# A change to a kernel

A Trainium2 kernel in raw Bass. Each change is traced through the code before it is run; then its result is given, and at the end why.

## The inputs

From the reference program:

~~~python
D_MODEL = 2048
BATCH = 1
SEQ = 256
DEPTH = 2
CHUNK = 64
MIX_A = D_MODEL
MIX_B = D_MODEL
MIX = MIX_A + MIX_B
H_A = 8
DV_A = MIX_A // H_A
DK_A = DV_A // 2
QK_A = H_A * DK_A
H_B = 8
DB = MIX_B // H_B
CONV_W = 4
LRU_C = 8.0
EPS = 1e-6
SEG_SIZES = [2 * QK_A, MIX_A, MIX_A, MIX_A, H_A, H_A, MIX_B, MIX_B]
SPLIT_AT = [int(s) for s in np.cumsum(SEG_SIZES)[:-1]]
N_IN = int(sum(SEG_SIZES))
DEPTH_2 = 4
N_MIXERS = 3
HEAD_DIM = 128
MIX_WIDTH = (3 * D_MODEL) // 4
MIX_HEADS = MIX_WIDTH // HEAD_DIM
MEM_WIDTH = D_MODEL // 4
MEM_HEADS = MEM_WIDTH // HEAD_DIM
BRANCH_WIDTH = MIX_WIDTH + MEM_WIDTH
N_MEM = 256
GMLP_GROUP = 128
Q_BLOCK = 128
DIFF_HEAD_DIM = HEAD_DIM // 2
REL_BUCKETS = 32
REL_MAX_DIST = 128
NEG = -1e30
A_IN = 2 * MIX_WIDTH + MEM_WIDTH + BRANCH_WIDTH
B_IN = 3 * MIX_WIDTH + MIX_HEADS + MEM_WIDTH + BRANCH_WIDTH
C_IN = 3 * MIX_WIDTH + MEM_WIDTH + BRANCH_WIDTH
N_A = (DEPTH_2 + 2) // 3
N_B = (DEPTH_2 + 1) // 3
N_C = DEPTH_2 // 3
def setup_inputs(seed=0):
    out = dict(first_inputs(seed))
    for name, value in second_inputs(seed + 1).items():
        if name != "x":
            out[name + "_2"] = value
    return out
def setup_inputs(seed=0):
    import zlib
    import numpy as np
    out = dict(_drawn_inputs(seed))
    spreads = {}
    factors = {'i_bias': 8.0,
     'head_norm_g': 4.263,
     'b_a': 8.0,
     'b_x': 8.0,
     'mem_norm_g_2': 8.0,
     'mem_q_norm_g_2': 8.0,
     'mem_k_norm_g_2': 8.0,
     'a_ln_g_2': 5.253,
     'a_ln_b_2': 8.0,
     'b_q_norm_g_2': 8.0,
     'b_k_norm_g_2': 8.0,
     'c_q_norm_g_2': 8.0,
     'c_k_norm_g_2': 7.994,
     'c_subln_g_2': 8.0}
    for name, (base, spread) in spreads.items():
        noise = np.random.default_rng([zlib.crc32(name.encode()), seed]).standard_normal(out[name].shape)
        drawn = base * np.exp(spread * noise) if base else spread * noise
        out[name] = __import__('jax').numpy.asarray(drawn.astype(out[name].dtype))
    for name, factor in factors.items():
        out[name] = (out[name] * factor).astype(out[name].dtype)
    return out
~~~

## The kernel

This version passes the check below. Parts that the changes do not touch are left out, as marked.

~~~python
from contextlib import ExitStack
import concourse.bass as bass
import numpy as np
from concourse import mybir
F32 = mybir.dt.float32
F32R = mybir.dt.float32r
ALU = mybir.AluOpType
ACT = mybir.ActivationFunctionType
AX = mybir.AxisListType
P = 128
D = 2048
S = 256
KT = D // P
CH = 512
NB = 8
KB = KT // NB
RING = 4
LEAD = 3
FIRST = 2
MEM_AT = (0, 2, 4, 6)
TBC = 16
EPS = 1e-6
HA = 8
DV = 256
COL_QK, COL_V, COL_O, COL_ZA = 0, 2048, 4096, 6144
COL_G = 8192
COL_XB = 8208
COL_ZB = 10256
MIXW = 1536
MH = 12
NG, HG, QC, LB, LW, BA, BX, LM = 0, 16, 32, 96, 112, 176, 192, 208
NPAR = 224
NG2, FGN, MQ, MK_, BQ, BK, CQ, CK, CS = 0, 64, 80, 84, 88, 89, 90, 91, 92
NPAR2 = 93
C_ID, C_TRI, C_CAUSAL, C_BLK, C_BMUL, C_ONE = 0, 128, 384, 768, 1152, 1280
N_CONST = C_ONE + 1
def bucket_onehot():
    oh = np.zeros((32, 384), np.float32)
    first = BUCKET_FIRST
    for r in range(383):
        rel = r - 255
        n = abs(rel)
        b = n if n < 8 else 8 + sum(n >= f for f in first)
        oh[(16 if rel > 0 else 0) + b, r] = 1.0
    return oh
BUCKET_FIRST = (12, 16, 23, 32, 46, 64, 91)
# ... lines 47 to 60 left out
    def __init__(self, kind, *, l=0, j=0, h=0, hh=0, m=0, p=0, i=0, a=0, r=0, w=0, grp=0,
                 src=None, dst=None, ready=None, kt0=0, gain=None, rs=None, sub=0, store=None, hn=None,
                 taps=0, bias=0, g=None, two=False, cols=0, weights=None, xt=None, chunk=None, mode=None,
                 bank=None, gives=None, at=None, pt=None, ms=None, to=None, form=None, par=0, emptied=None,
                 order=None, times=None):
        self.kind = kind
        self.l, self.j, self.h, self.hh, self.m, self.p = l, j, h, hh, m, p
        self.i, self.a, self.r, self.w, self.grp = i, a, r, w, grp
        self.src, self.ready, self.dst, self.kt0, self.gain, self.store = src, ready, dst, kt0, gain, store
        self.rs, self.sub, self.taps, self.bias, self.to = rs, sub, taps, bias, to
        self.two, self.cols, self.weights = two, cols, weights
        self.hn, self.g, self.xt, self.chunk, self.at, self.pt, self.ms = hn, g, xt, chunk, at, pt, ms
        self.mode, self.bank, self.gives = mode, bank, gives
        self.times = times
        self.form, self.par, self.emptied, self.order = form, par, emptied, order
BANKS = {
# ... lines 77 to 80 left out
    "sv": {"sc": "sv_out", "nm": "sv_out"}, "params": {"tr": "par_out"}, "tbias": {"nm": "tb_out"},
    "wst": {"tr": "ws_out"},
}
EMPTIED = {"hn": "hn_out", "vt": "vt_out", "cq": "cq_x", "cx": "cx_x", "mv": "mv_out", "to": "to_out",
           "gt": "gt_out", "zb": "zb_out", "ge": "ge_x", "ox": "ox_out"}
TIMES = {"tp_pe": 2, "tp_hi": 2, "tp_lo": 2, "ge_o": 2, "ge_x": 2, "ge_y": 2, "ge_t": 2}
class Plan:
    def __init__(self):
        self.slots = []
        self.at = {}
        self.chunks = 0
        self.blocks = 0
        self.emptier = [None, None]
    def here(self):
        return len(self.slots)
    def piece(self, slot, kind, **kw):
        p = Piece(kind, **kw)
        self.at.setdefault(slot, []).append(p)
        return p
    def empty(self, n):
        self.slots += [None] * n
    def chunk(self, weights, form, src, kind, need=None, order=None, **kw):
        par = self.chunks % 2
        c = Piece("chunk", weights=weights, form=form, src=src, par=par, emptied=self.emptier[par],
                  order=order or range(NB))
        self.chunks += 1
        for i in range(NB):
            self.slots.append((c, i, self.blocks, (need or {}).get(i)))
            self.blocks += 1
        c.done = self.blocks
        e = self.piece(self.here(), kind, chunk=c, **kw)
        self.emptier[par] = (EMPTIED[kind], e)
        return e
    def pair(self, a, b, ends, need=None):
        cs = []
        for weights, form, src, kind, kw in (a, b):
            par = self.chunks % 2
            cs.append(Piece("chunk", weights=weights, form=form, src=src, par=par, emptied=self.emptier[par],
                            order=kw.pop("order", None) or range(NB)))
            self.chunks += 1
        out, start = [], 0
        for end in ends:
            for c, (_, _, _, kind, kw) in zip(cs, (a, b)):
                for i in range(start, end):
                    self.slots.append((c, i, self.blocks, (need or {}).get(i) if c is cs[0] else None))
                    self.blocks += 1
                if end == NB:
                    c.done = self.blocks
                    e = self.piece(self.here(), kind, chunk=c, **kw)
                    self.emptier[c.par] = (EMPTIED[kind], e)
                    out.append((e, self.here()))
            start = end
        return out
    def close(self):
        self.empty(max(self.at) + 1 - self.here())
        count, last, holder, used = {}, {}, {}, {}
# ... lines 137 to 153 left out
def make_plan():
    pl = Plan()
    def tp(slot, src, ready, dst, kt0, gain):
        return pl.piece(slot, "tp", src=src, ready=ready, dst=dst, kt0=kt0, gain=gain)
    def tiles(pieces, signal="tp_lo", where=(0, 2, 4, 6)):
        if signal == "tp_lo":
            return {i + h: (signal, p, h) for i, p in zip(where, pieces) for h in range(2)}
        return {i: (signal, p) for i, p in zip(where, pieces)}
    def gate_rows(slot, two):
        pl.piece(slot, "gates_row", two=two)
        for r in range(2):
            pl.piece(slot + 1 + r, "gates_ser", two=two, r=r)
        pl.piece(slot + 3, "gates_sum", two=two)
        if two:
            pl.piece(slot + 4, "gates_exp")
# ... lines 169 to 182 left out
    xt = []
# ... lines 184 to 195 left out
                     ("par", NG + 4 * i, 1)))
    for l in range(2):
        base = pl.here()
        pl.piece(base + 1, "rs", dst="x")
        pl.piece(base + 4, "rx")
        for j in range(4):
            pl.chunk(("w_in", l, COL_QK + CH * j, 0), "feat", "u", "cq", need=tiles(xt) if j == 0 else None)
            for r in range(2):
                pl.piece(pl.here() + 1 + r, "conv", to="cq", r=r, l=l, taps=QC + 4 * j)
            pl.piece(pl.here() + 3, "cqs", j=j)
        pl.piece(base + 33, "gates_w", cols=16, weights=("w_in", l, COL_G))
        g = pl.piece(base + 36, "gates_mm", xt=xt[3])
        pl.piece(base + 39, "gates_in", g=g, l=l, two=True)
# ... lines 209 to 216 left out
            for hh in range(2):
                ms = pl.piece(s + 1 + 2 * hh, "ms", l=l, h=2 * p + hh)
                pl.piece(s + 2 + 2 * hh, "mo", ms=ms, l=l, h=2 * p + hh, hh=hh)
            mf = pl.piece(s + 5, "mf", l=l, p=p)
            ya.append(tp(s + 8, "o", ("mf_out", mf), "y", 4 * p, ("par", l * NPAR + HG + 4 * p, 1)))
        def lru_in(p):
            pl.chunk(("w_in", l, COL_XB + CH * p, 0), "feat", "u", "cx")
            for r in range(2):
                pl.piece(pl.here() + 1 + r, "conv", to="cx", r=r, l=l, taps=LW + 4 * p, bias=LB + 4 * p)
            c = pl.here() + 1
            if p == 0:
                c += 3
            for w in range(2):
                pl.piece(c + 3 + w, "lgate", l=l, p=p, w=w)
            pl.piece(c + 5, "lru", l=l, p=p)
            pl.piece(c + 6, "lri", l=l, p=p)
            pl.piece(c + 7, "lra", l=l, p=p)
            pl.piece(c + 8, "lrt", l=l, p=p)
            pl.piece(c + 9, "lrs", l=l, p=p)
        def lru_gate(p):
            pl.chunk(("w_in", l, COL_ZB + CH * p, 0), "feat", "u", "zb")
            pl.piece(pl.here() + 4, "lrz", l=l, p=p)
            lr.append(pl.piece(pl.here() + 5, "lry", l=l, p=p))
        pl.piece(pl.here() + 5, "load_wax", l=l, p=0)
        lru_in(0)
        for j in range(4):
            pl.chunk(("w_out", l, CH * j, 0), "tok", "y", "ox", j=j, store=False,
# ... lines 244 to 250 left out
        xt = []
# ... lines 252 to 266 left out
    for i in range(4):
        kind = "ABCA"[i]
        w_in = {"A": ("a_w_in_2", i // 3), "B": ("b_w_in_2", 0), "C": ("c_w_in_2", 0)}[kind]
# ... lines 270 to 273 left out
        need = tiles(xt)
        def gate(grp):
            pl.chunk(w_in + (col_g + CH * grp, 0), "tok", "u", "gt")
        def queries(col, sub, gain, dst, need=None):
            hn = pl.chunk(w_in + (col, 0), "tok", "u", "hn", need=need, rs="x", sub=sub)
            pl.piece(pl.here() + 3, "qt", hn=hn, gain=gain, dst=dst, store=None)
# ... lines 280 to 337 left out
        need = tiles([ts[0], ts[1], tm, ts[2]])
        order = [0, 1, 2, 3, 6, 7, 4, 5]
        xt = []
# ... lines 341 to 351 left out
    return pl.close()
def log1p_poly(x, s, s2, acc, step, parts=(0, 1, 2)):
    def run(v):
        if 0 in parts:
# ... lines 356 to 365 left out
        step(v.scalar_tensor_tensor(out=acc, in0=acc, scalar=1.0, in1=s, op0=ALU.add, op1=ALU.mult))
        step(v.tensor_scalar(acc, acc, 2.0, None, ALU.mult))
    return run
def program(nc, A, out):
    pl = make_plan()
    V, SC_E, T, G = nc.vector, nc.scalar, nc.tensor, nc.gpsimd
    with ExitStack() as ctx:
        def sb(name, shape, dt=F32):
            return ctx.enter_context(nc.sbuf_tensor(name, shape, dt))
        def bank(name, n):
            return ctx.enter_context(nc.psum_tensor(name, [P, n, 512], F32))
        sems = {}
        def sem(name):
            if name not in sems:
                sems[name] = ctx.enter_context(nc.semaphore(name))
            return sems[name]
        RAW = sb("weights_raw", [P, RING, KB, CH])
        WH = sb("weights_hi", [P, RING, KB, CH], F32R)
        WL = sb("weights_lo", [P, RING, KB, CH], F32R)
        ACTS = {"u": (sb("u_hi", [P, KT, S], F32R), sb("u_lo", [P, KT, S], F32R)),
                "y": (sb("y_hi", [P, KT, S], F32R), sb("y_lo", [P, KT, S], F32R))}
        X = sb("x_rows", [P, 2, D])
        CST = sb("constants_sb", [P, N_CONST])
        PAR = sb("params_one", [P, 2 * NPAR])
        PAR2 = sb("params_two", [P, NPAR2])
        PARQ = sb("query_gains", [P, NPAR2])
        SM = sb("smalls", [P, 256])
        QKB = sb("qk_tiles", [P, 4096])
        W = sb("work", [P, 13824])
        ACC = bank("acc", 4)
        TR = bank("tr", 2)
        SCB = bank("sc", 1)
        NMB = bank("nm", 1)
        kvd = nc.dram_tensor("kv_scratch", [4, 2, P, 1024], F32).ap()
        tbd = nc.dram_tensor("bias_scratch", [MH, TBC, 384], F32).ap()
        def view(t, at, *dims):
            n = int(np.prod(dims))
            v = t[:, at:at + n]
            if len(dims) == 2:
                v = v.rearrange("p (a b) -> p a b", b=dims[1])
            if len(dims) == 3:
                v = v.rearrange("p (a b c) -> p a b c", b=dims[1], c=dims[2])
            return v
        ID = CST[:, C_ID:C_ID + P]
        ONE = CST[:, C_ONE:C_ONE + 1].to_broadcast([P, P])
        TZ = view(W, 0, 2, 512)
        SZ = view(W, 1024, 2, 512)
        O = view(W, 2048, 2, 512)
        JK = view(W, 3072, 512)
        VB4 = view(W, 3584, 2, 2, 257)
        TO = view(W, 4612, 2, 512)
        E = view(W, 5636, 384)
        PTM = view(W, 6020, 384)
        XP = view(W, 6404, 4, 259)
        CV = view(W, 7440, 4, 256)
        ZB = view(W, 8464, 4, 256)
        TRB = view(W, 9488, 4, 256)
        TIB = view(W, 10512, 4, 256)
        SQB = view(W, 11536, 4, 256)
        ZT = view(W, 12560, 4, 256)
        ROWS_L = view(W, 10512, 7, 256)
        WGR_L = view(W, 8464, KT, 16)
        QT = view(W, 3584, 4, 256)
        KTB = view(W, 4608, 4, 256)
        VB = view(W, 5632, 2, 512)
        WGR_B = view(W, 5632, KT, 16)
        WGH = ACTS["y"][0][:, 0:8].rearrange("p k (a b) -> p (k a) b", b=P)
        WGL = ACTS["y"][1][:, 0:8].rearrange("p k (a b) -> p (k a) b", b=P)
        SQ = view(W, 6656, 2, 512)
        NBUF = view(W, 7680, 2, 512)
        LBM = [view(W, 8704, 384), view(W, 12560, 384)]
        PB = [view(W, 9216, 512), view(W, 9728, 512)]
        PTB = view(W, 10240, 512)
        BT = [view(W, 10752, 256), view(W, 11008, 256)]
        BM = [view(W, 11264, 384), view(W, 11776, 384)]
        ROWS_B = view(W, 11776, 7, 256)
        TBV = view(W, 12560, 384)
        TBL = view(W, 12160, MH)
        OH = view(W, 12944, 384)
        LNG = view(W, 3584, MIXW)
        LNB = view(W, 5120, MIXW)
        UG = view(W, 4608, 2, 512)
        WS = view(W, 7680, MH, P)
        GX = [view(W, 9728, 512), TZ[:, 0]]
        GT = [view(W, 3072, 512), TZ[:, 1]]
        VG = view(W, 10752, 2, MIXW)
        WAX = view(QKB, 2048, 2, 4, 256)
        FG = view(QKB, 0, D)
        MK = view(QKB, 2048, 4, 256)
        MV = view(QKB, 3072, 2, 512)
        WT = view(QKB, 0, MH, P)
        BSR = view(QKB, 1536, P)
        BST = view(QKB, 1664, MH)
        DG = view(W, 5636, 2, P)
        DG_B = view(W, 9216, 2, P)
        RB = sb("rms_rows", [P, S])
        MGT = sb("mem_gains", [P, 16])
        MGR = view(W, 640, P)
        DECAY = sb("lru_decay", [P, 2, 16])
        at = [0]
        def small(n):
            at[0] += n
            return SM[:, at[0] - n:at[0]]
        SSQ = small(8)
        MS = small(2)
        RSTD = {"x": small(2), "m": small(2), "f": small(2)}
        HALF = {"x": small(2), "m": small(2), "f": small(2)}
        SS = small(16)
        PWH = small(16)
        TW = small(16)
        DEN = small(4)
        R4 = small(4)
        R2 = small(4)
        ST_FLAT = small(36)
        ST = ST_FLAT[:, 0:24].rearrange("p (a b) -> p a b", b=6)
        MVS = small(8).rearrange("p (a b) -> p a b", b=2)
        VV = small(4)
        PW4 = small(4)
        SC4 = small(4)
        GC = small(32)
        NMX = small(4)
        SMX = small(4)
        RR = small(4)
        NLAM = small(1)
        LAMS = small(2)
        MH_ = small(16)
        GB = small(6)
        def wait(eng, name, p):
            if isinstance(p, Piece):
                p = (p.n + 1) * TIMES.get(name, 1)
            if p:
                eng.wait_ge(sem(name), p)
        def ref(eng, r):
            if r is not None and len(r) == 3:
                half(eng, r[0], r[1], r[2])
            elif r is not None:
                wait(eng, r[0], r[1])
        def half(eng, name, p, h):
            eng.wait_ge(sem(name), 2 * p.n + h + 1)
        block = ctx.enter_context(nc.Block())
        def gate_cols(w, raw, cols):
            if cols == MH:
                return w[:, :, 0:MH], raw[:, :, 0:MH]
            return (w[:, :, 0:64].rearrange("p k (g c) -> p k g c", c=32)[:, :, :, 0:HA],
                    raw.rearrange("p k (g c) -> p k g c", c=HA))
        def w_rows(weights, row0, rows, cols):
            name, l, col = weights
            return A[name][l][row0:row0 + rows, col:col + cols]
        def done(p):
            return p.chunk.done
        def param(gain, k):
            if gain[0] == "mg":
                return MGT[:, gain[1] + k:gain[1] + k + 1]
            if gain[0] == "par":
                return PAR[:, gain[1] + k:gain[1] + k + 1]
            c = gain[1] + (k if gain[2] == 1 else 0)
            return PAR2[:, c:c + 1]
        def acc(p):
            return ACC[:, 2 * p.chunk.par:2 * p.chunk.par + 2, :]
        @block.sync
        def _(sp):
            sp.dma_start(CST[:, C_ID:C_ID + P], A["consts"][:, C_ID:C_ID + P]).then_inc(sem("id_in"), 16)
            mem = A["mem_2"][0].rearrange("(t p) d -> p t d", p=P)
            for n in range(pl.here()):
                slot = pl.slots[n]
                if slot:
                    c, i, b, _ = slot
                    if b in MEM_AT:
                        j = MEM_AT.index(b)
                        cs = slice(CH * j, CH * j + CH)
                        sp.dma_start(X[:, :, cs], mem[:, :, cs]).then_inc(sem("x_in%d" % j), 16)
                    if b >= RING:
                        sp.wait_ge(sem("lo_done"), b - RING + 1)
                    name, l, col, row = c.weights
                    src = w_rows((name, l, col), row + c.order[i] * KB * P, KB * P, CH)
                    sp.dma_start(RAW[:, b % RING], src.rearrange("(t p) n -> p t n", p=P)).then_inc(
                        sem("loaded%d" % (b % RING)), 16)
        @block.gpsimd
        def _(pool):
            G.memset(MH_, -0.5).then_inc(sem("pool_const"), 1)
            pool.wait_ge(sem("x_in1"), 16)
            PR = view(W, 0, 5, P)
# ... lines 548 to 567 left out
            for c, name in ((0, "i_bias"), (2, "f_bias")):
                pool.dma_start(GB[0:HA, c:c + 2], A[name].rearrange("l h -> h l"),
                               allow_slow_non_contiguous=True).then_inc(sem("par_in"), 16)
            pool.dma_start(GB[0:MH, 4:5], A["b_b_f_2"].rearrange("l h -> h l"),
                           allow_slow_non_contiguous=True).then_inc(sem("par_in"), 16)
            LAMB = view(W, 1024, 256)
            pool.dma_start(LAMB, bass.AP(tensor=A["c_lam_2"].tensor, offset=0, ap=[[0, P], [1, 256]])
# ... lines 575 to 580 left out
            def bias_in(h):
                for a in range(P // TBC):
                    pool.dma_start(BT[h % 2][TBC * a:TBC * a + TBC],
                                   bass.AP(tensor=tbd.tensor, offset=h * TBC * 384 + P - 1 - TBC * a,
                                           ap=[[383, TBC], [1, 256]])).then_inc(sem("bt_in%d" % (h % 2)), 16)
            def power(src, dst, ready, p, gives, extra=None):
                wait(pool, ready, p)
                G.tensor_tensor(dst, src, MH_[:, 0:src.shape[1]], ALU.pow).then_inc(sem(gives), 1)
            for n in range(pl.here()):
                for p in pl.at[n]:
# ... lines 591 to 664 left out
        def stored(p):
            n_ = 0
            for q in ("qt", "vt"):
                r = p.last.get(q)
                while r is not None:
                    n_ += bool(r.store)
                    r = r.last.get(q)
            return n_
        @block.scalar
        def _(act):
            def split(b):
                act.wait_ge(sem("loaded%d" % (b % RING)), 16 * (b // RING + 1))
                if b >= RING:
                    act.wait_ge(sem("mm_done"), b - RING + 1)
                SC_E.activation(WH[:, b % RING], RAW[:, b % RING], ACT.Copy).then_inc(sem("hi_done"), 1)
            steps = [0]
            def step(ins):
                steps[0] += 1
                ins.then_inc(sem("act_step"), 1)
                act.wait_ge(sem("act_step"), steps[0])
            def tanh(dst, src, **kw):
                return SC_E.activation(dst, src, ACT.Tanh, **kw)
            act.dma_start(MGR[0:16], A["mem_norm_g_2"].rearrange("(k p) -> k p", p=P)).then_inc(sem("mg_in"), 16)
            for n in range(pl.here()):
# ... lines 689 to 696 left out
                for p in pl.at[n]:
# ... lines 698 to 715 left out
                    elif k == "tp":
                        if p.n == 0:
                            act.wait_ge(sem("mg_out"), 1)
                        wait(act, "mm_done", p.used.get(p.dst))
                        hi = ACTS[p.dst][0]
                        for j in range(4):
# ... lines 722 to 731 left out
                    elif k == "hn":
                        act.wait_ge(sem("mm_done"), done(p))
                        wait(act, "rs_hr", last["rs"])
                        wait(act, "hn_red", last.get("hn"))
# ... lines 736 to 755 left out
                    elif k == "vt":
                        act.wait_ge(sem("mm_done"), done(p))
                        wait(act, "rs_hr", last["rs"])
                        wait(act, "pv_pe", last.get("pv"))
# ... lines 760 to 763 left out
                        if p.store:
                            wait(act, "vt_out", p)
                            act.dma_start(kvd[p.store[1], 1], view(W, 5632, 1024)).then_inc(sem("kv_st"), 16)
                    elif k == "tbias":
                        act.wait_ge(sem("tb_pe"), 1)
                        SC_E.activation(TBV[0:MH], NMB[0:MH, 0, 0:384], ACT.Copy).then_inc(sem("tb_out"), 1)
                    elif k == "cqs":
                        wait(act, "cq_c", p)
                        wait(act, "yb_lo", last.get("lry"))
                        wait(act, "kv_st", 16 * 8)
                        tanh(TRB, CV, scale=0.5).then_inc(sem("cq_t"), 1)
                    elif k == "gates_w":
                        act.wait_ge(sem("wg_in"), 16 * (p.n + 1))
                        wait(act, "mm_done", p.used.get("y"))
                        hi, raw = gate_cols(WGH, WGR_L if p.cols == 16 else WGR_B, p.cols)
                        SC_E.activation(hi, raw, ACT.Copy).then_inc(sem("wg_hi"), 1)
                    elif k == "gates_row":
                        R = ROWS_L if p.two else ROWS_B
                        h = HA if p.two else MH
                        wait(act, "gl_a", p)
                        SC_E.activation(R[0:h, 2], R[0:h, 2], ACT.Exp, scale=-1.0).then_inc(sem("gl_e"), 1)
                    elif k == "gates_exp":
                        wait(act, "gl_b", last["gates_sum"])
                        SC_E.activation(ROWS_L[0:HA, 4], ROWS_L[0:HA, 4], ACT.Exp, scale=-1.0).then_inc(sem("gl_x"), 1)
                    elif k == "mv":
                        act.wait_ge(sem("mm_done"), done(p))
                        wait(act, "rs_hr", last["rs"])
                        wait(act, "mo_pe", last.get("mo"))
# ... lines 792 to 795 left out
                    elif k == "to":
                        act.wait_ge(sem("mm_done"), done(p))
                        wait(act, "mo_out", last.get("mo"))
                        for t in range(2):
                            i = tanh(TO[:, t], acc(p)[:, t], scale=HALF["x"][:, t:t + 1])
                        i.then_inc(sem("to_out"), 1)
                    elif k == "gt":
                        act.wait_ge(sem("mm_done"), done(p))
                        wait(act, "rs_hr", last["rs"])
                        wait(act, "gt_out", last.get("gt"))
# ... lines 806 to 865 left out
                        act.wait_ge(sem("mm_done"), done(p))
# ... lines 867 to 883 left out
        def _(dve):
            steps = [0]
            def step(ins):
                steps[0] += 1
                ins.then_inc(sem("dve_step"), 1)
                dve.wait_ge(sem("dve_step"), steps[0])
            def split(b):
                dve.wait_ge(sem("hi_done"), b + 1)
                V.tensor_tensor(WL[:, b % RING], RAW[:, b % RING], WH[:, b % RING].bitcast(F32),
                                ALU.subtract).then_inc(sem("lo_done"), 1)
            def stt(dst, a, scalar, b, op0, op1):
                return V.scalar_tensor_tensor(out=dst, in0=a, scalar=scalar, in1=b, op0=op0, op1=op1)
            for n in range(pl.here()):
# ... lines 897 to 904 left out
                for p in pl.at[n]:
# ... lines 906 to 910 left out
                    elif k == "params":
# ... lines 912 to 915 left out
                        PL = PAR[:].rearrange("p (l c) -> p l c", l=2)
# ... lines 917 to 920 left out
                        LAMB = view(W, 1024, 4, 64)
# ... lines 922 to 929 left out
                    elif k == "params_log":
                        PL = PAR[:].rearrange("p (l c) -> p l c", l=2)
# ... lines 932 to 941 left out
                    elif k == "tp":
                        hi, lo = ACTS[p.dst]
                        for j in range(4):
# ... lines 945 to 952 left out
                            if j % 2:
                                i.then_inc(sem("tp_lo"), 1)
                    elif k == "rs":
                        wait(dve, "sq_out", last["sq"])
# ... lines 957 to 963 left out
                    elif k == "rx":
# ... lines 965 to 974 left out
                        wait(dve, "rx_pe", p)
                        V.tensor_copy(RB[:], NMB[:, 0, 0:256]).then_inc(sem("rx_out"), 1)
                    elif k == "hn":
                        m = 2 * p.sub
# ... lines 979 to 992 left out
                                                TW[:, t * p.sub:t * p.sub + p.sub].unsqueeze(2).to_broadcast([P, p.sub, d]),
                                                ALU.mult)
                        i.then_inc(sem("hn_out"), 1)
                    elif k in ("cq", "cx"):
                        dve.wait_ge(sem("mm_done"), done(p))
                        wait(dve, "rx_out", last["rx"])
                        for t in range(2):
                            i = V.tensor_tensor(XP[:, 2 * t:2 * t + 2, 3:259],
                                                acc(p)[:, t].rearrange("p (a b) -> p a b", b=256),
                                                RB[:].unsqueeze(1).to_broadcast([P, 2, S]), ALU.mult)
                        i.then_inc(sem(k + "_x"), 1)
                        wait(dve, k + "_x", p)
                    elif k == "conv":
                        wait(dve, "lw_pe", last.get("lgate"))
                        wait(dve, "cq_t", last.get("cqs"))
                        base = p.l * NPAR + p.taps
                        for tap in ((1, 0) if p.r else (3, 2)):
# ... lines 1010 to 1026 left out
                    elif k == "gates_w":
# ... lines 1028 to 1030 left out
                        hi, raw_cols = gate_cols(WGH, raw, p.cols)
                        V.tensor_tensor(lo, raw_cols, hi.bitcast(F32), ALU.subtract).then_inc(sem("wg_lo"), 1)
                    elif k == "gates_in":
                        wait(dve, "gm_pe", p.g)
                        wait(dve, "rx_out", last["rx"])
                        R = ROWS_L if p.two else ROWS_B
# ... lines 1037 to 1047 left out
                    elif k == "gates_row":
                        R = ROWS_L if p.two else ROWS_B
# ... lines 1050 to 1054 left out
                    elif k == "gates_ser":
                        R = ROWS_L if p.two else ROWS_B
# ... lines 1057 to 1059 left out
                    elif k == "gates_sum":
                        R = ROWS_L if p.two else ROWS_B
# ... lines 1062 to 1119 left out
                        wait(dve, "gt_out", last["gt"])
                        for t in range(2):
                            i = stt(O[:, t], O[:, t], HALF["x"][:, t:t + 1], SZ[:, t], ALU.mult, ALU.mult)
                        i.then_inc(sem("mf_out"), 1)
                    elif k == "zb":
                        dve.wait_ge(sem("mm_done"), done(p))
                        for t in range(2):
                            i = V.tensor_tensor(ZB[:, 2 * t:2 * t + 2], acc(p)[:, t].rearrange("p (a b) -> p a b", b=256),
                                                RB[:].unsqueeze(1).to_broadcast([P, 2, S]), ALU.mult)
                        i.then_inc(sem("zb_out"), 1)
                    elif k == "lri":
                        wait(dve, "lw_out", last["lgate"])
                        step(stt(TIB, TIB, 1.0, CV, ALU.add, ALU.mult))
                    elif k == "lra":
                        wait(dve, "lr_a", last["lru"])
                        wait(dve, "lr_sq", last["lru"])
# ... lines 1136 to 1142 left out
                    elif k == "lrz":
                        wait(dve, "lrz_t", p)
                        wait(dve, "lr_out", last["lrs"])
                        step(stt(ZT, ZT, 1.0, ZB, ALU.add, ALU.mult))
                        stt(ZT, SQB, 0.25, ZT, ALU.mult, ALU.mult).then_inc(sem("lrz_y"), 1)
                    elif k == "lry":
                        wait(dve, "yb_hi", p)
                        V.tensor_tensor(ACTS["y"][1][:, 4 * p.p:4 * p.p + 4], ZT,
                                        ACTS["y"][0][:, 4 * p.p:4 * p.p + 4].bitcast(F32), ALU.subtract).then_inc(sem("yb_lo"), 1)
                    elif k == "ox":
                        dve.wait_ge(sem("mm_done"), done(p))
                        for t in range(2):
                            x = X[:, t, CH * p.j:CH * p.j + CH]
# ... lines 1156 to 1165 left out
                    elif k == "lm":
                        wait(dve, "lm_pe", p)
                        V.tensor_reduce(NMX[:, 0:2], SCB[:, 0].rearrange("p (a b) -> p a b", b=256), AX.X, ALU.max,
                                        negate=True).then_inc(sem("lm_mx"), 1)
                    elif k == "lg":
                        wait(dve, "lg_pe", p)
                        wait(dve, "lg_exp", last["lg"].last.get("lg") if p.mode == "C" and p.n > MH else last.get("lg"))
                        src = (NMB if p.m else SCB)[:, 0, 0:384]
                        if p.mode == "B":
# ... lines 1175 to 1178 left out
                        lb, c = LBM[p.m], 2 * p.m
                        V.tensor_tensor(lb, src, mask, ALU.add).then_inc(sem("lg_l"), 1)
                        wait(dve, "lg_l", p)
                        V.tensor_reduce(NMX[:, c:c + 1], lb[:, 0:128], AX.X, ALU.max, negate=True)
# ... lines 1183 to 1273 left out
        def _(pe):
            def split3(dst, hi_l, lo_l, hi_r, lo_r, start, stop, **kw):
                T.matmul(dst, hi_l, hi_r, start=start, stop=False, **kw)
                T.matmul(dst, hi_l, lo_r, start=False, stop=False, **kw)
                return T.matmul(dst, lo_l, hi_r, start=False, stop=stop, **kw)
            for n in range(pl.here()):
                slot = pl.slots[n]
                if slot:
                    c, i, b, need = slot
                    if i == 0:
                        ref(pe, c.emptied)
                    ref(pe, need)
                    pe.wait_ge(sem("lo_done"), b + 1)
                    hi, lo = ACTS[c.src]
                    for t in range(KB):
                        kt = c.order[i] * KB + t
                        first, end = i == 0 and t == 0, i == NB - 1 and t == KB - 1
                        wh, wl = WH[:, b % RING, t], WL[:, b % RING, t]
                        if c.form == "tok":
                            for q in range(2):
                                cs = slice(q * P, q * P + P)
                                m = split3(ACC[:, 2 * c.par + q], hi[:, kt, cs], lo[:, kt, cs], wh, wl, first, end)
                        else:
                            for f in range(4):
                                fs = slice(f * P, f * P + P)
                                m = split3(ACC[:, 2 * c.par + f // 2, (f % 2) * S:(f % 2) * S + S], wh[:, fs], wl[:, fs],
                                           hi[:, kt], lo[:, kt], first and f % 2 == 0, end, skip_group_check=True)
                    m.then_inc(sem("mm_done"), 1)
                for p in pl.at[n]:
                    k, last = p.kind, p.last
                    for bank_ in p.prev:
                        ref(pe, p.prev[bank_])
                    if k == "mgain":
                        pe.wait_ge(sem("id_in"), 16)
                        pe.wait_ge(sem("mg_in"), 16)
                        T.transpose(NMB[:, 0, 0:16], MGR[0:16], ID[0:16, 0:16]).then_inc(sem("mg_pe"), 1)
                    elif k == "params":
                        pe.wait_ge(sem("par_in"), 16 * N_PAR_DMA)
                        PR = view(W, 0, 5, P)
                        for j in range(4):
                            T.transpose(TR[:, 0, 112 * j:112 * j + 112], PR[0:112, j], ID[0:112, 0:112])
                        T.transpose(TR[:, 1, 0:NPAR2], PR[0:NPAR2, 4], ID[0:NPAR2, 0:NPAR2]).then_inc(sem("par_pe"), 1)
                    elif k in ("tp", "qt"):
# ... lines 1317 to 1319 left out
                        else:
                            wait(pe, "hn_out", p.hn)
                            src = NBUF
                        for j in range(4):
# ... lines 1324 to 1328 left out
                    elif k == "rx":
                        wait(pe, "rx_dg", p)
                        dg = DG if p.n < 2 else DG_B
                        for t in range(2):
                            m = T.matmul(NMB[:, 0, P * t:P * t + P], ONE, dg[:, t], start=True, stop=True)
                        m.then_inc(sem("rx_pe"), 1)
                    elif k == "tbias":
                        T.matmul(NMB[0:MH, 0, 0:384], TBL[0:32], OH[0:32], start=True,
                                 stop=True).then_inc(sem("tb_pe"), 1)
                    elif k == "gates_mm":
                        wait(pe, "wg_lo", p)
                        wait(pe, "tp_lo", p.xt)
                        hi, lo = ACTS["u"]
                        for kt in range(KT):
                            m = split3(NMB[:, 0, 0:S], WGH[:, kt], WGL[:, kt], hi[:, kt], lo[:, kt], kt == 0, kt == KT - 1)
                        m.then_inc(sem("gm_pe"), 1)
                    elif k == "gates_col":
                        wait(pe, "gl_x", p)
                        for q, r in enumerate((0, 4)):
                            for t in range(2):
# ... lines 1349 to 1351 left out
                    elif k == "ms":
                        wait(pe, "cq_out", last["cqs"])
                        wait(pe, "gl_x", last["gates_col"])
                        q, kk = QKB[:, 256 * p.h:256 * p.h + 256], QKB[:, 2048 + 256 * p.h:2048 + 256 * p.h + 256]
                        T.matmul(TR[:, 0, 0:256], ID[0:HA, p.h:p.h + 1].to_broadcast([HA, P]), ROWS_L[0:HA, 3],
                                 start=True, stop=True)
                        T.matmul(SCB[:, 0, 0:256], kk[:, 0:P], q, start=True, stop=True)
                        T.matmul(SCB[:, 0, 256:384], kk[:, P:256], q[:, P:256], start=True, stop=True).then_inc(sem("ms_pe"), 1)
                    elif k == "mo":
                        wait(pe, "ms_p", p.ms)
                        wait(pe, "mv_out", last["mv"])
                        T.matmul(NMB[:, 0, 0:257], PTM[:, 0:128], VB4[:, 0, p.hh], start=True, stop=True)
                        T.matmul(SCB[:, 0, 0:257], PTM[:, 128:256], VB4[:, 0, p.hh], start=True, stop=False)
                        T.matmul(SCB[:, 0, 0:257], PTM[:, 256:384], VB4[:, 1, p.hh], start=False, stop=True).then_inc(sem("mo_pe"), 1)
                    elif k == "lgate":
                        wait(pe, "cx_c", last["cx"])
                        pe.wait_ge(sem("wax_in"), 32 * (p.n // 2 + 1))
                        for f in range(4):
                            h, jt = f // 2, f % 2
                            for it in range(2):
                                m = T.matmul(TR[:, h, 256 * jt:256 * jt + 256], WAX[:, p.w, 2 * h + it, jt * P:jt * P + P],
                                             CV[:, 2 * h + it], start=it == 0, stop=it == 1)
                        m.then_inc(sem("lw_pe"), 1)
                    elif k in ("lm", "lg"):
                        wait(pe, "qt_out", last["qt"])
                        if k == "lm":
                            pe.wait_ge(sem("kv_in"), 32 * (p.i + 1))
                            for t in range(2):
                                m = T.matmul(SCB[:, 0, 256 * t:256 * t + 256], QT[:, p.j, P * t:P * t + P], MK[:, p.j],
                                             start=True, stop=True)
                        else:
                            d0, d1 = (0, P) if p.mode == "B" else (64 * p.m, 64 * p.m + 64)
                            dst = (NMB if p.m else SCB)[:, 0]
                            if p.mode == "B":
                                wait(pe, "gl_b", last["gates_sum"])
                            for t in range(2):
                                nk = P * (t + 1)
# ... lines 1389 to 1397 left out
                    elif k == "pt":
                        if p.mode == "C":
                            wait(pe, "pt_r", p.pt)
                        else:
                            wait(pe, p.at[0].kind + "_exp", p.at[0])
                        for q in range(4 if p.mode == "mem" else 3):
                            m = T.transpose(TR[:, 0, P * q:P * q + P], PB[0][:, P * q:P * q + P], ID)
                        m.then_inc(sem("pt_pe"), 1)
                    elif k == "pv":
                        wait(pe, "pt_out", p.pt)
                        if p.mode == "mem":
                            vv, parts = MV, ((0, ((0, 0), (1, 1))), (1, ((2, 0), (3, 1))))
                        else:
                            wait(pe, "vt_out", last["vt"])
                            vv, parts = VB, ((0, ((0, 0),)), (1, ((1, 0), (2, 1))))
                        for t, terms in parts:
# ... lines 1414 to 1432 left out
HEAD = 128
LAM_INIT = 0.8 - 0.6 * float(np.exp(-0.3 * 2))
N_PAR_DMA = 26
_INS = ["x", "norm_g", "w_in", "i_bias", "f_bias", "qk_conv", "head_norm_g", "lru_conv_w", "lru_conv_b", "w_a",
# ... lines 1437 to 1440 left out
def kernel(**inputs):
# ... lines 1442 to 1448 left out
    for name, a in given.items():
        arrays[f"in_{name}_dram"] = a
        args[name] = nc.dram_tensor(f"in_{name}_dram", a.shape, mybir.dt.from_np(a.dtype), kind="ExternalInput").ap()
    out = nc.dram_tensor("out_dram", (1, S, D), F32, kind="ExternalOutput").ap()
# ... lines 1453 to 1456 left out
~~~

## The check

Each version is built for the chip and then run in the instruction-level simulator with its race detector on. The run must end, and the outputs must be finite and agree with the reference within bounds. A version can fail by a data race, a semaphore race, a deadlock, NaN or inf, wrong values, a read of memory that it has not written, or a refusal by the build. The simulator fills memory that was never written with NaN and refuses most reads of bytes that still belong to an earlier tile. The race detector takes semaphore waits and drains, with what follows from them, as order. Queue order serves between TensorE's matmuls and transposes, except in the row-tile case below; on another engine it does not order a compute instruction's write after an earlier compute instruction's read, whatever the distance. It also counts as data races, when nothing orders them, two engines on one PSUM bank and 32-partition quadrant, reads included; two matmuls from different row tiles of one tiling mode into one bank and quadrant; and two Pool instructions in which different Q7 cores both read or both write the same 16 partitions, the cores being counted from each operand's start partition. A wait on an engine's compute instruction covers its earlier compute instructions. Most reads of SBUF or PSUM bytes last written under another tensor's name are refused, padding included.

## Change 1, to the kernel above

~~~diff
--- before.py
+++ after.py
@@ -84,6 +84,7 @@
 EMPTIED = {"hn": "hn_out", "vt": "vt_out", "cq": "cq_x", "cx": "cx_x", "mv": "mv_out", "to": "to_out",
            "gt": "gt_out", "zb": "zb_out", "ge": "ge_x", "ox": "ox_out"}
 TIMES = {"tp_pe": 2, "tp_hi": 2, "tp_lo": 2, "ge_o": 2, "ge_x": 2, "ge_y": 2, "ge_t": 2}
+SIZE = {"tok": NB, "wide": NB // 2}
 class Plan:
     def __init__(self):
         self.slots = []
@@ -102,9 +103,9 @@
     def chunk(self, weights, form, src, kind, need=None, order=None, **kw):
         par = self.chunks % 2
         c = Piece("chunk", weights=weights, form=form, src=src, par=par, emptied=self.emptier[par],
-                  order=order or range(NB))
+                  order=order or range(SIZE[form]))
         self.chunks += 1
-        for i in range(NB):
+        for i in range(SIZE[form]):
             self.slots.append((c, i, self.blocks, (need or {}).get(i)))
             self.blocks += 1
         c.done = self.blocks
@@ -116,7 +117,7 @@
         for weights, form, src, kind, kw in (a, b):
             par = self.chunks % 2
             cs.append(Piece("chunk", weights=weights, form=form, src=src, par=par, emptied=self.emptier[par],
-                            order=kw.pop("order", None) or range(NB)))
+                            order=kw.pop("order", None) or range(SIZE[form])))
             self.chunks += 1
         out, start = [], 0
         for end in ends:
@@ -124,7 +125,7 @@
                 for i in range(start, end):
                     self.slots.append((c, i, self.blocks, (need or {}).get(i) if c is cs[0] else None))
                     self.blocks += 1
-                if end == NB:
+                if end == SIZE[c.form]:
                     c.done = self.blocks
                     e = self.piece(self.here(), kind, chunk=c, **kw)
                     self.emptier[c.par] = (EMPTIED[kind], e)
@@ -199,7 +200,12 @@
         pl.piece(base + 1, "rs", dst="x")
         pl.piece(base + 4, "rx")
         for j in range(4):
-            pl.chunk(("w_in", l, COL_QK + CH * j, 0), "feat", "u", "cq", need=tiles(xt) if j == 0 else None)
+            halves = [(("w_in", l, COL_QK + CH * j + S * r, 0), "wide", "u", "cq", dict(r=r)) for r in range(2)]
+            if j == 0:
+                pl.pair(*halves, (2, 4), need={t: ("tp_lo", p) for t, p in enumerate(xt)})
+            else:
+                for *what, kw in halves:
+                    pl.chunk(*what, **kw)
             for r in range(2):
                 pl.piece(pl.here() + 1 + r, "conv", to="cq", r=r, l=l, taps=QC + 4 * j)
             pl.piece(pl.here() + 3, "cqs", j=j)
@@ -220,7 +226,8 @@
             mf = pl.piece(s + 5, "mf", l=l, p=p)
             ya.append(tp(s + 8, "o", ("mf_out", mf), "y", 4 * p, ("par", l * NPAR + HG + 4 * p, 1)))
         def lru_in(p):
-            pl.chunk(("w_in", l, COL_XB + CH * p, 0), "feat", "u", "cx")
+            for r in range(2):
+                pl.chunk(("w_in", l, COL_XB + CH * p + S * r, 0), "wide", "u", "cx", r=r)
             for r in range(2):
                 pl.piece(pl.here() + 1 + r, "conv", to="cx", r=r, l=l, taps=LW + 4 * p, bias=LB + 4 * p)
             c = pl.here() + 1
@@ -234,7 +241,8 @@
             pl.piece(c + 8, "lrt", l=l, p=p)
             pl.piece(c + 9, "lrs", l=l, p=p)
         def lru_gate(p):
-            pl.chunk(("w_in", l, COL_ZB + CH * p, 0), "feat", "u", "zb")
+            for r in range(2):
+                pl.chunk(("w_in", l, COL_ZB + CH * p + S * r, 0), "wide", "u", "zb", r=r)
             pl.piece(pl.here() + 4, "lrz", l=l, p=p)
             lr.append(pl.piece(pl.here() + 5, "lry", l=l, p=p))
         pl.piece(pl.here() + 5, "load_wax", l=l, p=0)
@@ -382,7 +390,8 @@
         RAW = sb("weights_raw", [P, RING, KB, CH])
         WH = sb("weights_hi", [P, RING, KB, CH], F32R)
         WL = sb("weights_lo", [P, RING, KB, CH], F32R)
-        ACTS = {"u": (sb("u_hi", [P, KT, S], F32R), sb("u_lo", [P, KT, S], F32R)),
+        U = sb("u_split", [P, KT, 2, S], F32R)
+        ACTS = {"u": (U[:, :, 0], U[:, :, 1]),
                 "y": (sb("y_hi", [P, KT, S], F32R), sb("y_lo", [P, KT, S], F32R))}
         X = sb("x_rows", [P, 2, D])
         CST = sb("constants_sb", [P, N_CONST])
@@ -511,6 +520,8 @@
         def w_rows(weights, row0, rows, cols):
             name, l, col = weights
             return A[name][l][row0:row0 + rows, col:col + cols]
+        def wide(ring, b):
+            return ring[:, b % RING].rearrange("p t (c n) -> p (t c) n", n=S)
         def done(p):
             return p.chunk.done
         def param(gain, k):
@@ -537,8 +548,12 @@
                     if b >= RING:
                         sp.wait_ge(sem("lo_done"), b - RING + 1)
                     name, l, col, row = c.weights
-                    src = w_rows((name, l, col), row + c.order[i] * KB * P, KB * P, CH)
-                    sp.dma_start(RAW[:, b % RING], src.rearrange("(t p) n -> p t n", p=P)).then_inc(
+                    if c.form == "wide":
+                        src = w_rows((name, l, col), row + c.order[i] * 2 * KB * P, 2 * KB * P, S)
+                    else:
+                        src = w_rows((name, l, col), row + c.order[i] * KB * P, KB * P, CH)
+                    dst = wide(RAW, b) if c.form == "wide" else RAW[:, b % RING]
+                    sp.dma_start(dst, src.rearrange("(t p) n -> p t n", p=P)).then_inc(
                         sem("loaded%d" % (b % RING)), 16)
         @block.gpsimd
         def _(pool):
@@ -767,6 +782,17 @@
                     elif k == "tbias":
                         act.wait_ge(sem("tb_pe"), 1)
                         SC_E.activation(TBV[0:MH], NMB[0:MH, 0, 0:384], ACT.Copy).then_inc(sem("tb_out"), 1)
+                    elif k in ("cq", "cx"):
+                        act.wait_ge(sem("mm_done"), done(p))
+                        wait(act, "cq_c", p.n // 2 if k == "cq" else 4 * (p.n // 8 + 1))
+                        wait(act, "cx_c", p.n // 8 * 4 if k == "cq" else p.n // 2)
+                        SC_E.activation(XP[:, 2 * p.r:2 * p.r + 2, 3:259], acc(p)[:, :, S:2 * S], ACT.Copy
+                                        ).then_inc(sem(k + "_l"), 1)
+                    elif k == "zb":
+                        act.wait_ge(sem("mm_done"), done(p))
+                        wait(act, "lrz_y", last.get("lrz"))
+                        SC_E.activation(ZB[:, 2 * p.r:2 * p.r + 2], acc(p)[:, :, S:2 * S], ACT.Copy
+                                        ).then_inc(sem("zb_l"), 1)
                     elif k == "cqs":
                         wait(act, "cq_c", p)
                         wait(act, "yb_lo", last.get("lry"))
@@ -996,11 +1022,11 @@
                     elif k in ("cq", "cx"):
                         dve.wait_ge(sem("mm_done"), done(p))
                         wait(dve, "rx_out", last["rx"])
-                        for t in range(2):
-                            i = V.tensor_tensor(XP[:, 2 * t:2 * t + 2, 3:259],
-                                                acc(p)[:, t].rearrange("p (a b) -> p a b", b=256),
-                                                RB[:].unsqueeze(1).to_broadcast([P, 2, S]), ALU.mult)
-                        i.then_inc(sem(k + "_x"), 1)
+                        x = XP[:, 2 * p.r:2 * p.r + 2, 3:259]
+                        wait(dve, k + "_l", p)
+                        step(V.tensor_tensor(x, acc(p)[:, :, 0:S], x, ALU.add))
+                        V.tensor_tensor(x, x, RB[:].unsqueeze(1).to_broadcast([P, 2, S]), ALU.mult
+                                        ).then_inc(sem(k + "_x"), 1)
                         wait(dve, k + "_x", p)
                     elif k == "conv":
                         wait(dve, "lw_pe", last.get("lgate"))
@@ -1123,10 +1149,11 @@
                         i.then_inc(sem("mf_out"), 1)
                     elif k == "zb":
                         dve.wait_ge(sem("mm_done"), done(p))
-                        for t in range(2):
-                            i = V.tensor_tensor(ZB[:, 2 * t:2 * t + 2], acc(p)[:, t].rearrange("p (a b) -> p a b", b=256),
-                                                RB[:].unsqueeze(1).to_broadcast([P, 2, S]), ALU.mult)
-                        i.then_inc(sem("zb_out"), 1)
+                        z = ZB[:, 2 * p.r:2 * p.r + 2]
+                        wait(dve, "zb_l", p)
+                        step(V.tensor_tensor(z, acc(p)[:, :, 0:S], z, ALU.add))
+                        V.tensor_tensor(z, z, RB[:].unsqueeze(1).to_broadcast([P, 2, S]), ALU.mult
+                                        ).then_inc(sem("zb_out"), 1)
                     elif k == "lri":
                         wait(dve, "lw_out", last["lgate"])
                         step(stt(TIB, TIB, 1.0, CV, ALU.add, ALU.mult))
@@ -1285,19 +1312,23 @@
                     ref(pe, need)
                     pe.wait_ge(sem("lo_done"), b + 1)
                     hi, lo = ACTS[c.src]
-                    for t in range(KB):
-                        kt = c.order[i] * KB + t
-                        first, end = i == 0 and t == 0, i == NB - 1 and t == KB - 1
-                        wh, wl = WH[:, b % RING, t], WL[:, b % RING, t]
+                    for t in range(2 * KB if c.form == "wide" else KB):
                         if c.form == "tok":
+                            kt = c.order[i] * KB + t
+                            first, end = i == 0 and t == 0, i == NB - 1 and t == KB - 1
+                            wh, wl = WH[:, b % RING, t], WL[:, b % RING, t]
                             for q in range(2):
                                 cs = slice(q * P, q * P + P)
                                 m = split3(ACC[:, 2 * c.par + q], hi[:, kt, cs], lo[:, kt, cs], wh, wl, first, end)
                         else:
-                            for f in range(4):
+                            kt = 2 * KB * i + t
+                            wh, wl = wide(WH, b)[:, t], wide(WL, b)[:, t]
+                            for f in range(2):
                                 fs = slice(f * P, f * P + P)
-                                m = split3(ACC[:, 2 * c.par + f // 2, (f % 2) * S:(f % 2) * S + S], wh[:, fs], wl[:, fs],
-                                           hi[:, kt], lo[:, kt], first and f % 2 == 0, end, skip_group_check=True)
+                                T.matmul(ACC[:, 2 * c.par + f], wh[:, fs], U[:, kt], start=kt == 0, stop=False,
+                                         skip_group_check=True)
+                                m = T.matmul(ACC[:, 2 * c.par + f, 0:S], wl[:, fs], hi[:, kt], start=False,
+                                             stop=kt == KT - 1, skip_group_check=True)
                     m.then_inc(sem("mm_done"), 1)
                 for p in pl.at[n]:
                     k, last = p.kind, p.last
@@ -1364,7 +1395,7 @@
                         T.matmul(SCB[:, 0, 0:257], PTM[:, 128:256], VB4[:, 0, p.hh], start=True, stop=False)
                         T.matmul(SCB[:, 0, 0:257], PTM[:, 256:384], VB4[:, 1, p.hh], start=False, stop=True).then_inc(sem("mo_pe"), 1)
                     elif k == "lgate":
-                        wait(pe, "cx_c", last["cx"])
+                        pe.wait_ge(sem("cx_c"), last["cx"].n // 2 + 1)
                         pe.wait_ge(sem("wax_in"), 32 * (p.n // 2 + 1))
                         for f in range(4):
                             h, jt = f // 2, f % 2
~~~

### Trace

**1. The diff in order.**
- `SIZE` maps "tok" to 8 and "wide" to 4 blocks. `chunk` and `pair` take their length from it.
- The QK, XB and ZB chunks of 8 "feat" blocks become two "wide" chunks of 4, with `r` = 0, 1. For j == 0 they form a pair with ends (2, 4).
- `u_hi` and `u_lo` become one tensor `U` [P, 16, 2, 256].
- `wide()` views a ring slot as [P, 4, 256]. The load takes 512 rows by 256 columns.
- ACT gains `cq`/`cx`/`zb`: it copies columns 256:512 of the acc banks to XP or ZB, with new semaphores `cq_l`, `cx_l`, `zb_l`.
- DVE adds columns 0:256 and then multiplies by RB.
- PE: one 512-column matmul against `U[:, kt]` and one 256-column matmul with the low weights.
- `lgate` waits `cx_c` >= `last["cx"].n // 2 + 1`.

**2. Load and indices.** For i = 0, rows 0..511 and `(t p)` give t = 0..3. The view `p t (c n) -> p (t c) n` of a [P, 2, 512] slot is contiguous, so it is [P, 4, 256] in 1024 elements. PE uses `kt = 2 * KB * i + t` with KB = 2: i = 0 gives 0..3, i = 2 gives 8..11, i = 3 gives 12..15. The split on ACT and DVE covers the whole slot elementwise, so the layout is indifferent. Columns `COL_QK + CH * j + S * r` with f = 0, 1 give feature block 2r + f, the index that `XP[:, 2 * p.r:...]` gets from banks 0 and 1.

**3. Does the sum come out?** The first matmul puts wh·hi in columns 0:256 and wh·lo in 256:512. The second adds wl·hi to 0:256. ACT's copy plus DVE's add gives the same three terms as before. At kt = 0 `start` is true on a matmul covering the full 512 columns of that bank. Each f has its own bank, so no group's bits are cleared by another's `first_mm`, as the Trainium skill's PSUM page describes. Only columns 0:256 end with `stop`; that page states `last_mm` has no observable effect, and `skip_group_check=True` is set. The output is 512 fp32, one bank. The moving operand is [128, 2, 256] against an output [128, 512]: equal counts, contiguous in `U` since hi and lo of one kt adjoin.

**4. Waits for u tiles.** The layer opens at slot `base`: c0 has i = 0, 1 at base, base+1; c1 i = 0, 1 at +2, +3; c0 i = 2, 3 at +4, +5; c1 i = 2, 3 at +6, +7. `need={t: ("tp_lo", p)}` makes c0 block i wait for 2(p.n+1), both halves of tile i, which covers kt 4i..4i+3. c1's blocks follow c0's. Could the wait at base+5 precede xt[3]'s own transpose on PE? Formerly half of xt[3] was needed at base+6, so its slot was at most base+5; now at most base+4 will do. The slots of `xt` are left out, so one slot's margin remains unproved. In tok phases tiles are placed within a few slots of their source, and no printed line puts one at base+5.

**5. Bank release.** c1 begins at base+2 and its `emptied` is the preceding chunk's evacuation, placed at slot base. DVE reaches slot base needing only blocks up to about base+3 split, for which RING = 4 asks mm_done of blocks before base. No cycle. For sequential wide chunks, the evacuation of a parity lies 4 slots before its next use. `cq_x`, `cx_x` and `zb_out` come from DVE after its wait on the ACT copy, so PE's wait covers both readers.

**6. PSUM collision between ACT and DVE?** Both read the same banks. DVE waits `k + "_l"` or `zb_l` at n + 1 first, and ACT increments once per piece. Ordered. PE writes only the other parity meanwhile.

**7. XP reuse.** ACT for cq waits `cq_c` >= n // 2. The `cqs` wait uses one `cq_c` per pair of convs. n = 0, 1 gives 0; n = 2, 3 gives 1; n = 8 (layer 1, j = 0) gives 4, plus `cx_c` >= 4. For cx, n = 0 gives cq_c >= 4 and cx_c >= 0; n = 8 gives cq_c >= 8 and cx_c >= 4. All convs of the previous four features have ended. Slots: e1 at base+8, conv at +9 and +10, cqs at +11, the next r = 0 piece at +12, so no wait looks forward.

**8. New writer ACT against older tenants of XP (W 6404..7440).** SQ at 6656 was read by `hn` on DVE, and VB at 5632..6656 by the `kv_st` DMA. ACT waits mm_done for the block at base+5. PE passed `rx` at base+4 before it, waiting `rx_dg`, so DVE's work up to the DG write is covered. DG (5636..5892) lies inside VB, so its hidden writer needs the same DMA order; that wait is left out. DVE's `hn` reads come earlier on DVE. The zero columns 0:3 are not touched by the new copy.

**9. ZB.** Is the r = 0 half of the next feature written before `lrz` has read it? `lrz` is at here+4, and the next feature's first `zb` comes in a later slot. ACT waits `lrz_y` of `last.get("lrz")`; DVE's `lrz` step read ZB, after `lrz_t` from ACT's tanh. Closed. In the first layer there is no lrz and `wait` skips. WGR_L shares 8464.., and its DVE reader at base+33 precedes many lo_done increments behind this mm_done. ACT's `lrz` wait on zb is left out; with `last["zb"]` it yields the r = 1 piece.

**10. DVE lines.** `step(...)` waits after the add, then the multiply reads x, so the read-after-write is fenced. One PSUM input and one SBUF input are legal; SBUF operands start at partition 0. The `rx_out` wait stays for cq and cx.

**11. lgate.** The last cx has n = 1, 3, ..., so n // 2 + 1 = 1, 2, ..., matching one `cx_c` per feature group. The next cx piece is well beyond the lgate slots.

**12. Other users.** `SIZE` lacks "feat", and every printed "feat" chunk is converted. `ACTS["u"]` members are now views, sliced as `hi[:, kt]`. WGH uses only y.

**13. Weighing.** No printed line yields a fault. The riskiest new access is ACT's write of XP while older readers exist; it is closed by `wait(act, "cq_c", ...)`, `wait(act, "cx_c", ...)` and, for the first piece, the mm_done chain through `rx_dg`. What remains is the unseen slot of xt[3] and hidden counts of `zb_out`. The forecast is a pass.

Verdict before the run: it passes the check (chance of passing: 79 in 100).

### Result

The version passed the check. It also gave the right result on a Trainium2 chip.

## Why change 1 passed

A near version was refused by the build:

~~~text
AssertionError: tensor_tensor: in0 and in1 cannot both be in PSUM; an instruction reads at most one non-scalar input from PSUM (copy one to SBUF first)
  line 1471, in kernel: program(nc, args, out)
  line 898, in program: @block.vector
  line 1015, in _: step(V.tensor_tensor(x, acc(p)[:, :, 0:S], acc(p)[:, :, S:2 * S], ALU.add))
~~~

From that version to this one:

~~~diff
--- before.py
+++ after.py
@@ -783,4 +783,15 @@
                         act.wait_ge(sem("tb_pe"), 1)
                         SC_E.activation(TBV[0:MH], NMB[0:MH, 0, 0:384], ACT.Copy).then_inc(sem("tb_out"), 1)
+                    elif k in ("cq", "cx"):
+                        act.wait_ge(sem("mm_done"), done(p))
+                        wait(act, "cq_c", p.n // 2 if k == "cq" else 4 * (p.n // 8 + 1))
+                        wait(act, "cx_c", p.n // 8 * 4 if k == "cq" else p.n // 2)
+                        SC_E.activation(XP[:, 2 * p.r:2 * p.r + 2, 3:259], acc(p)[:, :, S:2 * S], ACT.Copy
+                                        ).then_inc(sem(k + "_l"), 1)
+                    elif k == "zb":
+                        act.wait_ge(sem("mm_done"), done(p))
+                        wait(act, "lrz_y", last.get("lrz"))
+                        SC_E.activation(ZB[:, 2 * p.r:2 * p.r + 2], acc(p)[:, :, S:2 * S], ACT.Copy
+                                        ).then_inc(sem("zb_l"), 1)
                     elif k == "cqs":
                         wait(act, "cq_c", p)
@@ -1013,5 +1024,6 @@
                         wait(dve, "rx_out", last["rx"])
                         x = XP[:, 2 * p.r:2 * p.r + 2, 3:259]
-                        step(V.tensor_tensor(x, acc(p)[:, :, 0:S], acc(p)[:, :, S:2 * S], ALU.add))
+                        wait(dve, k + "_l", p)
+                        step(V.tensor_tensor(x, acc(p)[:, :, 0:S], x, ALU.add))
                         V.tensor_tensor(x, x, RB[:].unsqueeze(1).to_broadcast([P, 2, S]), ALU.mult
                                         ).then_inc(sem(k + "_x"), 1)
@@ -1139,5 +1151,6 @@
                         dve.wait_ge(sem("mm_done"), done(p))
                         z = ZB[:, 2 * p.r:2 * p.r + 2]
-                        step(V.tensor_tensor(z, acc(p)[:, :, 0:S], acc(p)[:, :, S:2 * S], ALU.add))
+                        wait(dve, "zb_l", p)
+                        step(V.tensor_tensor(z, acc(p)[:, :, 0:S], z, ALU.add))
                         V.tensor_tensor(z, z, RB[:].unsqueeze(1).to_broadcast([P, 2, S]), ALU.mult
                                         ).then_inc(sem("zb_out"), 1)
~~~

The wide form leaves each result in two halves of a PSUM bank: `0:S` holds high·high plus low·high, and `S:2 * S` holds high·low. They must be added, and both lie in PSUM. The near version did this in one `V.tensor_tensor(x, acc(p)[:, :, 0:S], acc(p)[:, :, S:2 * S], ALU.add)`. The build refused it, naming that `cq`/`cx` line: an instruction reads at most one non-scalar input from PSUM. The `zb` line had the same form; the message does not reach it.

The rule comes from the message, and the Trainium skill's PSUM page agrees for the chip: a second PSUM tensor input reads as zeros without an error. Without the refusal, the high·low term would likely be lost (not run).

This version has ACT copy `S:2 * S` into `XP` or `ZB`, and DVE then adds `acc(p)[:, :, 0:S]` and that SBUF view. `wait(dve, k + "_l", p)` and `wait(dve, "zb_l", p)` order the copy before the add and keep ACT and DVE off the same bank together. The `cq_c`, `cx_c` and `lrz_y` waits keep ACT from overwriting buffers whose readers are unfinished.

The trace in hindsight. The forecast was right. Step 10 decides it: "One PSUM input and one SBUF input are legal". Steps 6, 7 and 9 order the copy that makes this possible.

Step 9 is false in "In the first layer there is no lrz". Each `lru_gate` adds an `lrz`, so only the pieces before the first one, r = 0 and 1 of the first group, lack it; the first layer's later groups wait on `lrz_y`.

Step 13 ranks the `XP` reuse as riskiest, though the near version broke at the add's operands.

Steps 4, 8 and 9 rested partly on left-out lines: the slot of `xt[3]`, the `kv_st` order, and ACT's `lrz` wait. The passing result settles these for the check.

To carry over. When a change splits a PSUM sum into two halves that VectorE must add, check that each VectorE instruction takes at most one tensor input from PSUM. Then check that the copy of the other half is waited for and that its SBUF target is free.
